# A change to a kernel

A Trainium2 kernel in Tile. Each change is traced through the code before it is run; then its result is given, and at the end why.

## The inputs

From the reference program:

~~~python
D_MODEL = 1024
BATCH = 1
SEQ = 1024
DEPTH = 1
D_MIX = D_MODEL
HEAD_DIM = 64
ATTN_WIDTH = D_MIX // 2
CONV_WIDTH = D_MIX - ATTN_WIDTH
N_HEADS = ATTN_WIDTH // HEAD_DIM
N_KV_HEADS = 2
GQA_GROUP = N_HEADS // N_KV_HEADS
KV_WIDTH = N_KV_HEADS * HEAD_DIM
N_CONV_GROUPS = CONV_WIDTH // HEAD_DIM
WINDOW = 128
CONV_K = 3
IN_WIDTH = ATTN_WIDTH + 2 * KV_WIDTH + 3 * CONV_WIDTH
N_KEYS = 128
N_EXPERTS = N_KEYS * N_KEYS
PEER_HEADS = 8
PEER_TOPK = 16
D_KEY = 256
D_HALF = D_KEY // 2
PEER_CHUNK = 128
EPS = 1e-6
NEG = -1e30
kernel_name = "hybrid_swa_sink_shortconv_peer_adaln"
_drawn_inputs = setup_inputs
def setup_inputs(seed: int = 0) -> dict:
    key = jax.random.key(seed)
    ks = jax.random.split(key, 20)
    D = D_MODEL
    f32 = jnp.float32
    return {
        "x": jax.random.normal(ks[0], (BATCH, SEQ, D), f32),
        "c": jax.random.normal(ks[1], (BATCH, D), f32),
        "w_ada": jax.random.normal(ks[2], (D, 6 * D), f32) * D ** -0.5,
        "b_ada": jax.random.normal(ks[3], (6 * D,), f32) * 0.02,
        "norm1_g": 1.0 + 0.02 * jax.random.normal(ks[4], (D,), f32),
        "w_in": jax.random.normal(ks[5], (D, IN_WIDTH), f32) * D ** -0.5,
        "b_in": jax.random.normal(ks[6], (IN_WIDTH,), f32) * 0.02,
        "attn_sinks": jax.random.normal(ks[7], (N_HEADS,), f32) * 0.5,
        "conv_w": jax.random.normal(ks[8], (CONV_K, CONV_WIDTH), f32) * CONV_K ** -0.5,
        "attn_out_g": 1.0 + 0.02 * jax.random.normal(ks[9], (ATTN_WIDTH,), f32),
        "conv_out_g": 1.0 + 0.02 * jax.random.normal(ks[10], (CONV_WIDTH,), f32),
        "w_out": jax.random.normal(ks[11], (D_MIX, D), f32) * D_MIX ** -0.5,
        "b_out": jax.random.normal(ks[12], (D,), f32) * 0.02,
        "norm2_g": 1.0 + 0.02 * jax.random.normal(ks[13], (D,), f32),
        "w_query": jax.random.normal(ks[14], (D, PEER_HEADS * D_KEY), f32) * D ** -0.5,
        "peer_keys1": jax.random.normal(ks[15], (PEER_HEADS, N_KEYS, D_HALF), f32) * D_HALF ** -0.5,
        "peer_keys2": jax.random.normal(ks[16], (PEER_HEADS, N_KEYS, D_HALF), f32) * D_HALF ** -0.5,
        "peer_u": jax.random.normal(ks[17], (N_EXPERTS, D), f32) * D ** -0.5,
        "peer_v": jax.random.normal(ks[18], (N_EXPERTS, D), f32) * PEER_HEADS ** -0.5,
        "final_g": 1.0 + 0.02 * jax.random.normal(ks[19], (D,), f32),
    }
def setup_inputs(seed=0):
    import zlib
    import numpy as np
    out = dict(_drawn_inputs(seed))
    spreads = {}
    factors = {'norm1_g': 2.99,
     'b_in': 2.671,
     'attn_sinks': 173.701,
     'attn_out_g': 14.636,
     'conv_out_g': 14.258,
     'b_out': 10.459,
     'norm2_g': 10.682,
     'final_g': 21.519}
    for name, (base, spread) in spreads.items():
        noise = np.random.default_rng([zlib.crc32(name.encode()), seed]).standard_normal(out[name].shape)
        drawn = base * np.exp(spread * noise) if base else spread * noise
        out[name] = __import__('jax').numpy.asarray(drawn.astype(out[name].dtype))
    for name, factor in factors.items():
        out[name] = (out[name] * factor).astype(out[name].dtype)
    return out
~~~

## The kernel

This version passes the check below. Parts that the changes do not touch are left out, as marked.

~~~python
from contextlib import ExitStack
from itertools import chain
import concourse.bass as bass
import concourse.tile as tile
from concourse import mybir
from concourse.masks import make_identity
from concourse._compat import with_exitstack
F32 = mybir.dt.float32
F32R = mybir.dt.float32r
BF16 = mybir.dt.bfloat16
I32 = mybir.dt.int32
U32 = mybir.dt.uint32
AF = mybir.ActivationFunctionType
ALU = mybir.AluOpType
PSUM = bass.MemoryType.PSUM
P = 128
T = 1024
D = 1024
NT = T // P
NC = D // P
NK = 128
EPS = 1e-6
NEG = -1e30
LOW = -3.0e38
SPARSE = [2, 6, 7]
DENSE = [0, 1, 3, 4, 5]
DENSE_CH = [(0, 3), (3, 2)]
GROUPS = [[0, 1, 2], [3, 4, 5], [6, 7]]
ND = len(DENSE)
WD = ND * P
TG = 32
NTG = WD // TG
CB = 4
SPREAD = 0.96
ROWS = (3, 7)
VRAW = 3
RATE_F = {("p", 1): 0.3, ("q", 1): 0.0, ("p", 2): 0.1, ("q", 2): 0.0}
RATE_G = {("p", 1): 0.65, ("q", 1): 0.0, ("p", 2): 1.25, ("q", 2): 0.4}
PACED = {mybir.EngineType.DVE, mybir.EngineType.Pool}
ORDERED = {mybir.EngineType.PE, mybir.EngineType.DVE, mybir.EngineType.Activation, mybir.EngineType.Pool, mybir.EngineType.SP}
V_BADA = 0
V_BIN = 48
V_N1 = 66
V_N2 = 74
V_MG = 82
V_CW = 90
V_C = 102
V_BO = 110
V_NCOL = 118
B_K = 4
class Beside:
    def __init__(self, gen):
        self.gen, self.due, self.done = gen, 0.0, 0
    def run(self, cost, rate):
        self.due += cost * rate
        while self.due >= 1.0 and self.gen is not None:
            self.due -= 1.0
            self.done += 1
            if next(self.gen, None) is None:
                self.gen = None
    def rest(self):
        while self.gen is not None:
            self.run(1.0, 1.0)
@with_exitstack
def block_kernel(
    ctx: ExitStack,
    tc: tile.TileContext,
    x: bass.AP,
    vecs: bass.AP,
    w_ada: bass.AP,
    b_ada: bass.AP,
    w_in: bass.AP,
    sinks: bass.AP,
    w_out: bass.AP,
    norm2_g: bass.AP,
# ... lines 76 to 82 left out
):
    nc = tc.nc
    cst = ctx.enter_context(tc.tile_pool(name="cst", bufs=1))
    dr = ctx.enter_context(tc.tile_pool(name="dr", bufs=1, space=bass.MemoryType.DRAM))
    ident = cst.tile([P, P], F32, name="ident")
    make_identity(nc, ident)
    eps = cst.tile([P, 1], F32, name="eps")
    nc.vector.memset(eps, EPS)
    vec = cst.tile([P, V_NCOL], F32, name="vec")
    nc.sync.dma_start(vec, vecs)
    sink = cst.tile([P, 8], F32, name="sink")
    nc.sync.dma_start(sink, sinks.partition_broadcast(P))
    sc = cst.tile([P, NC], F32, name="sc")
    nc.scalar.activation(sc, vec[:, V_C : V_C + NC], AF.Silu)
    acol = cst.tile([P, 48], F32, name="acol")
    A1 = cst.tile([P, NC], F32, name="A1")
    A2 = cst.tile([P, NC], F32, name="A2")
    gb = cst.tile([P, NC], F32, name="gb")
    zc = cst.tile([P, 4, 2], F32, name="zc")
    nc.vector.memset(zc, 0.0)
    hDH = cst.tile([P, NC, WD], F32R, name="hDH")
    hDL = cst.tile([P, NC, WD], F32R, name="hDL")
    x1_d = [dr.tile([P, D], F32, name=f"x1d{i}") for i in range(NT)]
    h2_d = {i: dr.tile([P, D], F32, name=f"h2d{i}") for i in SPARSE}
    a2_d = dr.tile([1, D], F32, name="a2_d")
    g2_d = dr.tile([1, D], F32, name="g2_d")
    s2_d = dr.tile([1, D], F32, name="s2_d")
    G_d = dr.tile([NTG, P, NK * TG], F32, name="G_d")
    idx = {}
    gates = {}
    def rms_rstd(srcs, dst, junk, name):
        n = len(srcs)
        ss = cst.tile([P, n], F32, tag="ss", name=f"ss_{name}", bufs=2)
        for i, s in enumerate(srcs):
            nc.scalar.activation(junk, s, AF.Square, accum_out=ss[:, i : i + 1])
        rt = cst.tile([P, n], F32, tag="rt", name=f"rt_{name}", bufs=2)
        nc.scalar.activation(rt, ss, AF.Sqrt, scale=1.0 / D, bias=eps)
        nc.vector.reciprocal(dst, rt)
    def top16(vals, v, ix):
        nc.vector.max(v[:, 0:8], vals)
        nc.vector.max_index(ix[:, 0:8], v[:, 0:8], vals)
        nc.vector.match_replace(vals, v[:, 0:8], vals, LOW)
        nc.vector.max(v[:, 8:16], vals)
        nc.vector.max_index(ix[:, 8:16], v[:, 8:16], vals)
    gp = ctx.enter_context(tc.tile_pool(name="gp", bufs=ROWS[0]))
    gs = ctx.enter_context(tc.tile_pool(name="gs", bufs=1))
    slx = ExitStack()
    with ExitStack() as fctx:
        sl_ = slx.enter_context(tc.tile_pool(name="sl", bufs=1, side="right"))
        fs = fctx.enter_context(tc.tile_pool(name="fs", bufs=1))
        pctx = ExitStack()
        ps_a = pctx.enter_context(tc.tile_pool(name="ps_a", bufs=4, space=PSUM, reuse_waits="tile"))
        ps_t = pctx.enter_context(tc.tile_pool(name="ps_t", bufs=4, space=PSUM, reuse_waits="tile"))
        def bank(which, name):
            return (ps_a if which == "a" else ps_t).tile([P, 512], F32, tag="b", name=name)
        NS = 1 + max(len(g) for g in GROUPS)
        kT = fs.tile([P, NS * P], F32, name="kT")
        vt = fs.tile([P, NS, P], F32, name="vt")
        mask = fs.tile([P, 2 * P], F32, name="mask")
# ... lines 142 to 148 left out
        sel = fs.tile([P, 7, 14], F32, name="sel")
# ... lines 150 to 153 left out
        selT = fs.tile([14, 7, P], F32, name="selT")
        for i in range(7):
            pt = bank("t", f"selT_ps{i}")
            nc.tensor.transpose(pt[:14, :P], sel[:, i, :], ident)
            nc.vector.tensor_copy(selT[:, i, :], pt[:14, :P])
        iota4 = sl_.tile([P, NK, 4], BF16, name="iota4")
        nc.gpsimd.iota(
            iota4, pattern=[[1, NK], [0, 4]], base=0, channel_multiplier=0, allow_small_or_imprecise_dtypes=True
        )
        class Weights:
            def __init__(self):
                self.src = [(w_in, k) for k in range(18)] + [(w_out, k) for k in range(NC)]
                self.src += [(w_query, k) for k in range(16)]
                self.src *= len(GROUPS)
                self.at, self.ready = 0, []
            def load(self):
# ... lines 170 to 174 left out
                raw = fs.tile([P, NC, P], F32, tag="wraw", name=f"raw_{name}", bufs=2)
                nc.sync.dma_start(raw.rearrange("p c j -> p (c j)"), dram[k])
                for q in range(2):
                    src = raw[:, q * (NC // 2) : (q + 1) * (NC // 2), :]
                    H = fs.tile([P, NC // 2, P], F32R, tag="wH", name=f"H_{name}_{q}", bufs=4)
                    L = fs.tile([P, NC // 2, P], F32R, tag="wL", name=f"L_{name}_{q}", bufs=4)
                    nc.scalar.copy(H, src)
                    nc.gpsimd.tensor_tensor(L, src, H.bitcast(F32), op=ALU.subtract)
                    self.ready.append((H, L))
            def take(self):
                if not self.ready:
                    self.load()
                hl = [self.ready.pop(0), self.ready.pop(0)]
                self.load()
                return hl
        weights = Weights()
        def fp_small(name):
            return cst.tile([P, 48], F32, tag="hc", name=name)
        class Front:
            def __init__(self, tiles, chunks, hH, hL, key):
                self.tiles, self.hH, self.hL, self.fp, self.key = tiles, hH, hL, None, key
                self.n = len(tiles)
                self.W = self.n * P
                self.chunks = [(a * P, n * P, a, n) for a, n in chunks]
                self.weights = weights
                self.cost = sum(24 * (w / 2350.0 + 0.014) for _, w, _, _ in self.chunks)
            def tmp(self, name):
                return self.fp.tile([P, self.W + 2], F32, tag="t", name=name, bufs=5)
            def sq(self, name):
                return self.fp.tile([P, 512], F32, tag="s", name=name, bufs=4)
            def big(self, name):
                return self.fp.tile([P, 8 * self.W], F32, tag="big", name=name, bufs=2)
            def lin(self, name):
                parts = self.weights.take()
                res = []
                for o, w, a, n in self.chunks:
                    ps = bank("a", f"lin_{self.key}{name}_{a}")
                    k = 0
                    for q, (H, L) in enumerate(parts):
                        for wt, h in ((H, self.hH), (H, self.hL), (L, self.hH)):
                            for c in range(NC // 2):
# ... lines 216 to 219 left out
                                k += 1
                    res.append((slice(o, o + w), ps[:, :w], a, n))
                return res
            def put(self, c, hf, o=0, beside=False):
                sl = slice(o, o + hf.shape[1])
                if c % 2 or beside:
                    nc.scalar.copy(self.hH[:, c, sl], hf)
                else:
                    nc.vector.tensor_copy(self.hH[:, c, sl], hf)
                sub = nc.gpsimd if beside else nc.vector
                sub.tensor_tensor(self.hL[:, c, sl], hf, self.hH[:, c, sl].bitcast(F32), op=ALU.subtract)
# ... lines 231 to 247 left out
            def rows_norm(self, dst, xb, rstd):
                for i in range(self.n):
                    if i % 2:
                        nc.vector.tensor_scalar(dst[:, i, :], xb[:, i, :], rstd[:, i : i + 1], None, op0=ALU.mult)
                    else:
                        nc.scalar.activation(dst[:, i, :], xb[:, i, :], AF.Copy, scale=rstd[:, i : i + 1])
            def first_norm(self, by=None, xb=None, hT=None):
                xb = (by or self).load_x(f"xa{self.key}", self, xb)
                yield
                rstd1 = cst.tile([P, self.n], F32, tag=f"rstd1_{self.n}", name=f"rstd1_{self.key}", bufs=2)
# ... lines 258 to 270 left out
            def put_all(self):
                for c in range(NC):
                    self.put(c, self.hT[:, c, :], 0, True)
            def load_x(self, name, of=None, xb=None):
                of = of or self
                if xb is None:
                    xb = self.big(f"{name}{self.key}")[:, : 8 * of.W].rearrange("p (a d) -> p a d", d=D)
                for j, i in enumerate(of.tiles):
                    nc.sync.dma_start(xb[:, j, :], x[i * P : (i + 1) * P, :])
                return xb
            def att_scores(self, j, qo):
# ... lines 282 to 286 left out
                def small(tag):
                    return cst.tile([P, 8], F32, tag=tag, name=f"{tag}{i}", bufs=2)
                mx = small("mx")
                S = []
# ... lines 291 to 336 left out
            def att_out(self, j, qo, S):
# ... lines 338 to 340 left out
                for kv in range(2):
                    for half in halves:
# ... lines 343 to 350 left out
                        pT = self.fp.tile([P, 512], F32, tag="pT", name=f"pTs{i}_{kv}{half}", bufs=2)
# ... lines 352 to 360 left out
            def head_norm(self, mixr, m0, m1):
# ... lines 362 to 386 left out
                hr = self.fp.tile([16, W], F32, tag="hr", name=f"hr{key}{m0}")
# ... lines 388 to 395 left out
            def run(self, prev=0, extra=None, modulate1=None, after=None):
# ... lines 397 to 484 left out
                ss8 = cst.tile([P, n, NC], F32, tag="ss8", name=f"ss8_{key}")
                for m in range(NC):
# ... lines 487 to 489 left out
                    for sl, ps, a, nn in res:
# ... lines 491 to 502 left out
                        for i in range(n):
                            junk = gs.tile([P, P], BF16, tag="junk", name=f"junk2{key}_{m}_{i}")
# ... lines 505 to 508 left out
                rstd2 = cst.tile([P, n], F32, tag="rstd2", name=f"rstd2_{key}")
                ss2 = cst.tile([P, n], F32, tag="ss2", name=f"ss2_{key}")
# ... lines 511 to 531 left out
                for hs in range(16):
                    for _ in range(0 if hs < 2 or hs == 15 else 2 if hs >= 9 else 1):
                        next(pre, None)
                    ky = fs.tile([P, P], F32, tag="key", name=f"key{key}_{hs}", bufs=2)
                    nc.sync.dma_start(ky, keysT[hs])
                    qq = self.tmp(f"qqs{key}_{hs}")
                    S = self.tmp(f"Sk{key}_{hs}")
# ... lines 539 to 556 left out
                    for j, i in enumerate(self.tiles):
                        if hs == 0:
                            tb[i] = sl_.tile([P, 2, 16, 8], BF16, tag="tb", name=f"tb{i}", bufs=ND)
                        if s == 0:
                            tvs[j] = sl_.tile([P, 2, 16], F32, tag=f"tv{j}", name=f"tv{i}_{h}", bufs=2)
                        ti = sl_.tile([P, 16], U32, tag="ti", name=f"ti{i}_{hs}", bufs=4)
# ... lines 563 to 568 left out
        def pairs_head(i, h, tv):
            if h == 0:
                scv[i] = sl_.tile([P, 8, 16], F32, tag="scv", name=f"scv{i}", bufs=ND)
                ci[i] = sl_.tile([P, 8, 16], U32, tag="ci", name=f"ci{i}", bufs=ND)
            cand = sl_.tile([P, 80], F32, tag="cand", name=f"cand{i}_{h}", bufs=2)
# ... lines 574 to 583 left out
        def select(i):
            sc_ = scv[i]
            if i in SPARSE:
                gt = cst.tile([P, P], F32, tag="gates", name=f"gates{i}", bufs=len(SPARSE))
            else:
                gt = sl_.tile([P, P], F32, tag="gatesd", name=f"gates{i}")
# ... lines 590 to 592 left out
            gsu = sl_.tile([P, 8], F32, tag="gs", name=f"gs{i}")
# ... lines 594 to 599 left out
            cu = sl_.tile([P, P], U32, tag="cu", name=f"cu{i}")
            nc.vector.tensor_copy(cu.rearrange("p (k h) -> p k h", h=8), ci[i].rearrange("p h k -> p k h"))
            t0 = sl_.tile([P, P], U32, tag="t0", name=f"t0_{i}")
            nc.vector.tensor_scalar(t0, cu, 56.0, None, op0=ALU.add)
            nc.vector.tensor_scalar(t0, t0, 3, None, op0=ALU.logical_shift_right)
            fa = sl_.tile([P, P], F32, tag="fa", name=f"fa{i}")
            nc.vector.tensor_scalar(fa, t0, 8.0, 0.0, op0=ALU.subtract, op1=ALU.max)
            t1 = sl_.tile([P, P], F32, tag="t1", name=f"t1_{i}")
            nc.vector.tensor_scalar(t1, cu, 72.0, 0.0, op0=ALU.subtract, op1=ALU.max)
            ca = sl_.tile([P, P], BF16, tag="ca", name=f"ca{i}")
# ... lines 610 to 614 left out
            cb = sl_.tile([P, P], BF16, tag="cb", name=f"cb{i}")
# ... lines 616 to 618 left out
            for s, cc in ((0, ca), (1, cb)):
                e = sl_.tile([P, P], F32, tag=f"e{s}", name=f"e{i}{s}")
                for q in range(2):
                    sl = slice(64 * q, 64 * q + 64)
                    eq = sl_.tile([P, 16, 64], BF16, tag="eq", name=f"eq{i}{s}{q}")
# ... lines 624 to 639 left out
        def ada_acc(fp, n):
            acc = fp.tile([P, 512], F32, tag="adaacc", name=f"adaacc{n}", bufs=2)
            for q in range(4):
                w = fp.tile([P, D], F32, tag="wada", name=f"wada{n}_{q}", bufs=6).rearrange("p (k f) -> p k f", k=2)
# ... lines 644 to 653 left out
        def ada_col(n, acc):
            pt = bank("t", f"ada_c{n}")
            for j in range(4):
                nc.tensor.matmul(pt[:, j : j + 1], acc[:, j * P : (j + 1) * P], ones[:, 0:1], start=True, stop=True)
            nc.vector.tensor_add(
                acol[:, 4 * n : 4 * n + 4], pt[:, 0:4], vec[:, V_BADA + 4 * n : V_BADA + 4 * n + 4]
            )
        def ada_row(fp, n, acc, dst):
            pb = bank("t", f"ada_b{n}")
            nc.tensor.matmul(pb, ones, acc, start=True, stop=True)
            nc.sync.dma_start(dst, b_ada[n * 512 : n * 512 + 512].partition_broadcast(P))
            nc.vector.tensor_add(dst, dst, pb)
        def modulate1(fp, at_two):
            for n in range(4):
                ada_col(n, ada_acc(fp, n))
                if n == 1:
                    at_two()
            nc.vector.scalar_tensor_tensor(
                A1, acol[:, 8:16], 1.0, vec[:, V_N1 : V_N1 + NC], op0=ALU.add, op1=ALU.mult
            )
        def ada_rest(fp, n):
# ... lines 675 to 678 left out
            if n == 5:
                nc.vector.tensor_mul(gb, acol[:, 16:24], vec[:, V_BO : V_BO + NC])
            elif n in (6, 7):
                r = fp.tile([P, 512], F32, tag="adar", name=f"adar{n}", bufs=2)
                ada_row(fp, n, acc, r)
                nc.sync.dma_start(s2_d[:, hs], r[0:1, :])
            elif n in (8, 9):
                r = fp.tile([P, 512], F32, tag="adar", name=f"adar{n}", bufs=2)
                ada_row(fp, n, acc, r)
                n2 = fp.tile([P, 512], F32, tag="adaacc", name=f"n2_{n}", bufs=2)
                nc.sync.dma_start(n2, norm2_g[hs].partition_broadcast(P))
                nc.vector.scalar_tensor_tensor(r, r, 1.0, n2, op0=ALU.add, op1=ALU.mult)
                nc.sync.dma_start(a2_d[:, hs], r[0:1, :])
                if n == 9:
                    nc.vector.scalar_tensor_tensor(
                        A2, acol[:, 32:40], 1.0, vec[:, V_N2 : V_N2 + NC], op0=ALU.add, op1=ALU.mult
                    )
            elif n >= 10:
                r = fp.tile([P, 512], F32, tag="adar", name=f"adar{n}", bufs=2)
                ada_row(fp, n, acc, r)
                nc.sync.dma_start(g2_d[:, hs], r[0:1, :])
        def dense_gates(gg, tiles):
            for i in tiles:
                yield from dense_gates1(gg, i)
        def dense_gates1(gg, i):
            e1, e2 = yield from select(i)
            pt = bank("t", f"eT{i}")
            for k, s in enumerate((e1, e2, gates[i])):
                nc.tensor.transpose(pt[:, k * P : (k + 1) * P], s, ident)
            eT = gg.tile([P, 2, P], BF16, tag="eT", name=f"eT{i}", bufs=1)
            gT = gg.tile([P, P], F32, tag="gT", name=f"gT{i}", bufs=1)
            nc.scalar.copy(eT.rearrange("p a b -> p (a b)"), pt[:, : 2 * P])
            nc.scalar.copy(gT, pt[:, 2 * P : 3 * P])
            tg0 = DENSE.index(i) * (P // TG)
            pend = []
            for tg in range(P // TG):
                stg = gg.tile([P, NK, TG], F32, tag="stg", name=f"stg{i}_{tg}", bufs=2)
                for q in range(TG // 4):
                    t0 = tg * TG + q * 4
                    oh2 = gg.tile([P, 4, NK], F32, tag="oh2", name=f"oh2_{i}_{t0}", bufs=3)
                    nc.vector.tensor_tensor(
                        oh2,
                        iota4.rearrange("p e t -> p t e"),
                        eT[:, 1, t0 : t0 + 4].unsqueeze(2).to_broadcast([P, 4, NK]),
                        op=ALU.is_equal,
                    )
                    oh1 = gg.tile([P, NK, 4], BF16, tag="oh1", name=f"oh1_{i}_{t0}", bufs=2)
                    nc.vector.tensor_tensor(
                        oh1, iota4, eT[:, 0, t0 : t0 + 4].unsqueeze(1).to_broadcast([P, NK, 4]), op=ALU.is_equal
                    )
                    og = gg.tile([P, 4, NK], F32, tag="og", name=f"og_{i}_{t0}", bufs=3)
                    if q % 3 == 2:
                        for k in range(4):
                            nc.scalar.activation(
                                og[:, k, :], oh1[:, :, k], AF.Copy, scale=gT[:, t0 + k : t0 + k + 1]
                            )
                    else:
                        nc.gpsimd.tensor_tensor(
                            og,
                            oh1.rearrange("p e t -> p t e"),
                            gT[:, t0 : t0 + 4].unsqueeze(2).to_broadcast([P, 4, NK]),
                            op=ALU.mult,
                        )
                    if pend:
                        pend.pop()()
                    def matmuls(oh2=oh2, og=og, stg=stg, tg=tg, q=q):
                        ps = bank("t", f"G{i}_{tg}_{q}")
                        for k in range(4):
                            nc.tensor.matmul(
                                ps[:, k * NK : (k + 1) * NK], oh2[:, k, :], og[:, k, :], start=True, stop=True
                            )
                        nc.scalar.copy(
                            stg[:, :, q * 4 : q * 4 + 4].rearrange("p e t -> p t e"),
                            ps.rearrange("p (t e) -> p t e", t=4),
                        )
                        if q == TG // 4 - 1:
                            nc.sync.dma_start(G_d[tg0 + tg], stg.rearrange("p e t -> p (e t)"))
                    pend.append(matmuls)
                    yield 1.2
            pend.pop()()
        rows_in = [gp] * ROWS[0]
        made = []
        def row(name):
            pool = rows_in[len(made) % len(rows_in)]
            made.append(name)
            return pool.tile([P, D], F32, tag="row", name=name, bufs=rows_in.count(pool))
        def finish(i, acc):
            def load(name, src):
                t = row(f"{name}{i}")
                nc.sync.dma_start(t, src)
                return t
            g2 = load("g2", g2_d[0].partition_broadcast(P))
            yield
            yield
# ... lines 773 to 778 left out
            nc.vector.tensor_tensor(acc, acc, xr, op=ALU.add)
            fg = load("fg", final_g.partition_broadcast(P))
            yield
            ss = cst.tile([P, 1], F32, tag="ssf", name=f"ssf{i}", bufs=2)
            nc.scalar.activation(xr, acc, AF.Square, accum_out=ss)
            nc.scalar.activation(ss, ss, AF.Sqrt, scale=1.0 / D, bias=eps)
            yield
            yield
            r = cst.tile([P, 1], F32, tag="rf", name=f"rf{i}", bufs=2)
            nc.vector.reciprocal(r, ss)
            nc.vector.scalar_tensor_tensor(xr, acc, r, fg, op0=ALU.mult, op1=ALU.mult)
            yield
            nc.sync.dma_start(out[i * P : (i + 1) * P, :], xr)
        def choose(i):
            e1, e2 = yield from select(i)
            ix = cst.tile([P, P], I32, tag="idx", name=f"idx{i}", bufs=len(SPARSE))
            nc.vector.scalar_tensor_tensor(ix, e1, 128.0, e2, op0=ALU.mult, op1=ALU.add)
            idx[i] = ix
        def sparse_experts():
            CH = 8
# ... lines 799 to 801 left out
            for i in SPARSE:
# ... lines 803 to 808 left out
                for c in range(nch):
                    last = order.index((i, "u", c * CH + CH - 1))
                    at.setdefault(last + (2 if c else 0), []).append(("gelu", i, c))
                    at.setdefault(last + (5 if c else 0), []).append(("gate", i, c))
                at.setdefault(last + 1, []).append(("fetch", after.get(i), 0))
                at.setdefault(last + 5, []).append(("h2", after.get(i), 0))
            rows, hs, h2, acc, av, wv = [], {}, {}, {}, {}, {}
            fin = []
            def do(what, i, c):
                sl = slice(c * CH, c * CH + CH)
                if what == "gelu":
                    nc.scalar.activation(wv[i][:, sl], av[i][:, sl], AF.Gelu)
                elif what == "gate":
                    nc.vector.tensor_tensor(wv[i][:, sl], wv[i][:, sl], gates[i][:, sl], op=ALU.mult)
                elif i in SPARSE and what == "fetch":
                    hs[i] = row(f"hs{i}")
                    nc.sync.dma_start(hs[i], h2_d[i])
                elif i in SPARSE and what == "h2":
                    h2[i] = ps_g.tile([P, D], F32, tag="h2", name=f"h2_{i}")
                    nc.scalar.copy(h2[i], hs[i])
            def gather(n):
                if n < len(order):
                    i, which, j = order[n]
                    t = row(f"{which}{i}_{j}")
                    nc.gpsimd.indirect_dma_start(
                        out=t,
                        out_offset=None,
                        in_=peer_u if which == "u" else peer_v,
                        in_offset=bass.IndirectOffsetOnAxis(ap=idx[i][:, j : j + 1], axis=0),
                    )
                    rows.append(t)
            yield from choose(SPARSE[0])
            do("fetch", SPARSE[0], 0)
            do("h2", SPARSE[0], 0)
            sent = 0
            for n, (i, which, j) in enumerate(order):
# ... lines 845 to 848 left out
                if which == "u":
                    if j == 0:
                        av[i] = gs.tile([P, P], F32, tag="av", name=f"av{i}", bufs=2)
                        wv[i] = gs.tile([P, P], F32, tag="wv", name=f"wv{i}", bufs=2)
# ... lines 853 to 855 left out
                elif j == 0:
                    acc[i] = ps_g.tile([P, D], F32, tag="acc", name=f"acc{i}")
                    nc.vector.tensor_scalar(acc[i], t, wv[i][:, 0:1], None, op0=ALU.mult)
                else:
                    nc.vector.scalar_tensor_tensor(
                        acc[i], t, wv[i][:, j : j + 1], acc[i], op0=ALU.mult, op1=ALU.add
                    )
                for what in at.get(n, ()):
                    do(*what)
                if which == "v" and j == P - 1:
                    fin.append(finish(i, acc[i]))
                elif fin and next(fin[0], 1) == 1:
                    fin.pop(0)
                yield 1.0
            for _ in fin[0]:
                yield 1.0
        def front(q, hH, hL):
            return Front(GROUPS[q], [(0, len(GROUPS[q]))], hH, hL, f"g{q}")
# ... lines 874 to 877 left out
        def norm_ahead(fr, by, xb, hT):
            yield from fr.first_norm(by, xb, hT)
            if xb is None:
                fr.put_all()
        with tc.tile_pool(name="f0", bufs=1) as f0:
            rest = [lambda n=n: ada_rest(f0, n) for n in range(4, 12)]
            fronts[0].fp = f0
            ones = f0.tile([P, P], F32, name="ones")
            nc.vector.memset(ones, 1.0)
            hT = f0.tile([P, NC, P], F32, name="hT0")
# ... lines 888 to 894 left out
        ps_g = ctx.enter_context(tc.tile_pool(name="ps_g", bufs=1, space=PSUM, reuse_waits="tile"))
        pctx = ExitStack()
        ps_a = pctx.enter_context(tc.tile_pool(name="ps_a2", bufs=2, space=PSUM, reuse_waits="tile"))
        ps_t = pctx.enter_context(tc.tile_pool(name="ps_t2", bufs=2, space=PSUM, reuse_waits="tile"))
        gg = fctx.enter_context(tc.tile_pool(name="gg", bufs=1, reuse_waits="tile", side="right"))
# ... lines 900 to 902 left out
        def ahead_of_last():
            gates_of.rest()
            st = gg.tile([P, NK, TG], F32, tag="stg", name="stg_x", bufs=2).rearrange("p a b -> p (a b)")
            xb = st[:, 0 : 2 * D].rearrange("p (a d) -> p a d", d=D)
            return norm_ahead(last, fronts[1], xb, st[:, 2 * D : 4 * D].rearrange("p (c t) -> p c t", c=NC))
        with tc.tile_pool(name="f1", bufs=1, reuse_waits="tile") as f1:
# ... lines 909 to 913 left out
        with tc.tile_pool(name="f2", bufs=1, reuse_waits="tile") as f2:
            last.hH = f2.tile([P, NC, 2 * P], F32R, name="hSH")
            last.hL = f2.tile([P, NC, 2 * P], F32R, name="hSL")
# ... lines 917 to 924 left out
    dp = ctx.enter_context(tc.tile_pool(name="dp", bufs=1, reuse_waits="tile"))
    ps_d = ctx.enter_context(tc.tile_pool(name="ps_d", bufs=2, space=PSUM, reuse_waits="tile"))
    ps_v = ctx.enter_context(tc.tile_pool(name="ps_v", bufs=2, space=PSUM, reuse_waits="tile"))
    rows_in += [dp] * (ROWS[1] - ROWS[0])
    accs = []
    def dense_experts():
# ... lines 931 to 933 left out
        Wp = {}
        Vp = {}
        Gt = {}
        def load_G(k, q):
            if q == 0:
                Gt[k] = dp.tile([P, NTG, CB * TG], F32, tag="G", name=f"Gb{k}", bufs=2)
            n = NTG // CB
            nc.sync.dma_start(
                Gt[k][:, q * n : (q + 1) * n, :],
                G_d.rearrange("g p f -> p g f")[:, q * n : (q + 1) * n, k * CB * TG : (k + 1) * CB * TG],
            )
        def fetch_U(b):
            raw = dp.tile([P, NC, P], F32, tag="U", name=f"U{b}", bufs=2)
            nc.sync.dma_start(raw.rearrange("p c j -> p (c j)"), peer_uT[b])
            Ur[b] = raw
        def split_U(b, part):
            if part == 0:
                H = dp.tile([P, NC, P], F32R, tag="UH", name=f"UH{b}", bufs=2)
                nc.scalar.copy(H, Ur[b])
                Up[b] = [H]
            else:
                L = dp.tile([P, NC, P], F32R, tag="UL", name=f"UL{b}", bufs=2)
                nc.gpsimd.tensor_tensor(L, Ur.pop(b), Up[b][0].bitcast(F32), op=ALU.subtract)
                Up[b].append(L)
        def fetch_V(b, hf):
            raw = dp.tile([P, 512], F32, tag="V", name=f"V{b}_{hf}", bufs=VRAW)
            nc.sync.dma_start(raw, peer_v[b * P : (b + 1) * P, hf * 512 : hf * 512 + 512])
            Vr[b, hf] = raw
        def split_V(v, part):
            b, hf = v
            if part == 0:
                H = dp.tile([P, 512], F32R, tag="VH", name=f"VH{b}_{hf}", bufs=2 * CB)
                nc.scalar.copy(H, Vr[v])
                Vp[v] = [H]
            else:
                L = dp.tile([P, 512], F32R, tag="VL", name=f"VL{b}_{hf}", bufs=2 * CB)
                nc.gpsimd.tensor_tensor(L, Vr.pop(v), Vp[v][0].bitcast(F32), op=ALU.subtract)
                Vp[v].append(L)
        def A(b):
            UH, UL = Up.pop(b)
            w = dp.tile([P, WD], F32, tag="W", name=f"W{b}", bufs=2)
            for a, n in DENSE_CH:
                sl = slice(a * P, (a + n) * P)
                ps = ps_d.tile([P, 512], F32, tag="a", name=f"A{b}_{a}")
                k = 0
                for u, h in ((UH, hDH), (UH, hDL), (UL, hDH)):
                    for c in range(NC):
                        nc.tensor.matmul(
                            ps[:, : n * P], u[:, c, :], h[:, c, sl], start=(k == 0), stop=(k == 3 * NC - 1)
                        )
                        k += 1
                nc.scalar.activation(w[:, sl], ps[:, : n * P], AF.Gelu)
                yield n * 24 * (P / 2350.0 + 0.005)
            def weigh():
                g = Gt[b // CB][:, :, (b % CB) * TG : (b % CB + 1) * TG]
                w3 = w.rearrange("p (g t) -> p g t", t=TG)
                nc.vector.tensor_tensor(w3, w3, g, op=ALU.mult)
            def high():
                H = dp.tile([P, WD], F32R, tag="WH", name=f"WH{b}", bufs=CB + 1)
                nc.scalar.copy(H, w)
                Wp[b] = [H]
            def low():
                L = dp.tile([P, WD], F32R, tag="WL", name=f"WL{b}", bufs=CB + 1)
                nc.vector.tensor_tensor(L, w, Wp[b][0].bitcast(F32), op=ALU.subtract)
                Wp[b].append(L)
            posts.extend([weigh, high, low])
        def V(k, hf, t):
            hs = slice(hf * 512, hf * 512 + 512)
            ts_ = slice(t * P, (t + 1) * P)
            ps = ps_v.tile([P, 512], F32, tag="v", name=f"V{k}_{hf}_{t}")
            n = 0
            for b in range(k * CB, (k + 1) * CB):
                WH, WL = Wp[b]
                VH, VL = Vp[b, hf]
                for w, v in ((WH, VH), (WH, VL), (WL, VH)):
                    nc.tensor.matmul(ps, w[:, ts_], v, start=(n == 0), stop=(n == 3 * CB - 1))
                    n += 1
            def post():
                if k == 0:
                    nc.vector.tensor_copy(accs[0][:, t, hs], ps)
                else:
                    nc.vector.tensor_tensor(accs[0][:, t, hs], accs[0][:, t, hs], ps, op=ALU.add)
                if k + 1 == nk:
                    end_half(t, hf)
            posts.append(post)
        nk = NK // CB
        seq = [("A", b) for b in range(CB)]
        for k in range(nk):
            if k + 1 < nk:
                seq.append(("A", (k + 1) * CB))
            if k + 1 < nk:
                seq += [("V", k, hf, t) for hf in range(2) for t in range(ND)]
            else:
                seq += [("V", k, hf, t) for t in range(ND) for hf in range(2)]
            if k + 1 < nk:
                seq += [("A", b) for b in range((k + 1) * CB + 1, (k + 2) * CB)]
        todo = [(b, hf) for hf in range(2) for b in range(CB)]
        ahead = iter([(b, hf) for k in range(nk) for hf in range(2) for b in range(k * CB, (k + 1) * CB)])
        posts, fins, shared = [], [], []
        def load_ends():
            gather.rest()
            for name, src in (("g2", g2_d[0]), ("fg", final_g)):
                r = dp.tile([P, NC, P], F32, tag="U", name=name, bufs=2).rearrange("p c j -> p (c j)")
                nc.sync.dma_start(r, src.partition_broadcast(P))
                shared.append(r)
            for i in DENSE:
                xr = row(f"xr{i}")
                nc.sync.dma_start(xr, x1_d[i])
                ss = cst.tile([P, 2], F32, tag="sse", name=f"sse{i}", bufs=2)
                shared.append((xr, ss))
        def end_half(t, hf):
            hs = slice(hf * 512, hf * 512 + 512)
            a = accs[0][:, t, hs]
            xr, ss = shared[2 + t]
            nc.vector.tensor_tensor(a, a, shared[0][:, hs], op=ALU.mult)
            nc.vector.tensor_tensor(a, a, xr[:, hs], op=ALU.add)
            nc.scalar.activation(xr[:, hs], a, AF.Square, accum_out=ss[:, hf : hf + 1])
        def end_tile(t):
            i = DENSE[t]
            xr, ss = shared[2 + t]
            nc.vector.tensor_tensor(ss[:, 0:1], ss[:, 0:1], ss[:, 1:2], op=ALU.add)
            nc.scalar.activation(ss[:, 0:1], ss[:, 0:1], AF.Sqrt, scale=1.0 / D, bias=eps)
            yield
            nc.vector.reciprocal(ss[:, 1:2], ss[:, 0:1])
            for hs in (slice(0, 512), slice(512, 1024)):
                nc.vector.scalar_tensor_tensor(
                    xr[:, hs], accs[0][:, t, hs], ss[:, 1:2], shared[1][:, hs], op0=ALU.mult, op1=ALU.mult
                )
                nc.sync.dma_start(out[i * P : (i + 1) * P, hs], xr[:, hs])
        def fetch_next():
            v = next(ahead, None)
            if v is not None:
                fetch_V(*v)
        fetch_U(0)
        fetch_U(1)
        for q in range(CB):
            load_G(0, q)
        for _ in range(VRAW):
            fetch_next()
        split_U(0, 0)
        split_U(0, 1)
        for u in seq:
            isA = u[0] == "A"
            vs = [todo.pop(0) for _ in range(min(2 if isA else 1, len(todo)))]
            old = posts[:]
            posts.clear()
            if isA:
                b = u[1]
                if old:
                    old.pop(0)()
                if b + 1 < NK:
                    split_U(b + 1, 0)
                for v in vs:
                    split_V(v, 0)
                if b // CB + 1 < nk:
                    load_G(b // CB + 1, b % CB)
                if old:
                    old.pop(0)()
                for q, cost in enumerate(A(b)):
                    if q == 0:
                        if b + 1 < NK:
                            split_U(b + 1, 1)
                        if b + 2 < NK:
                            fetch_U(b + 2)
                        if old:
                            old.pop(0)()
                    else:
                        for v in vs:
                            split_V(v, 1)
                            fetch_next()
                    yield cost
            else:
                _, k, hf, t = u
                if k + 1 == nk and hf == t == 0:
                    load_ends()
                last = (k + 1) * CB - 1
                if last not in Wp:
                    while old:
# ... lines 1112 to 1115 left out
                for p in old[:2]:
                    p()
                yield 1.3
                for p in old[2:]:
                    p()
                for v in vs:
                    split_V(v, 1)
                    fetch_next()
                for f in fins[:]:
                    if next(f, 1) == 1:
                        fins.remove(f)
                if k + 1 == nk and hf == 0 and t > 0:
                    fins.append(end_tile(t - 1))
                if t == ND - 1 and k + 1 < nk:
                    todo += [(b, hf) for b in range((k + 1) * CB, (k + 2) * CB)]
                yield 1.3
        while posts:
            posts.pop(0)()
        fins.append(end_tile(ND - 1))
        for f in fins:
            for _ in f:
                pass
    left = len(SPARSE) * 256 + 14 - gather.done
    total = NK * (7.3 + 2.6 * 2 * ND / CB) * SPREAD
    with tc.manual_schedule(engines=ORDERED):
        for n, cost in enumerate(dense_experts()):
            for _ in range(0 if n < 1 or n > 8 else 2 if n < 8 else 9):
                next(chosen, None)
            if n == 8:
                slx.close()
                ap = ctx.enter_context(tc.tile_pool(name="ap", bufs=1, reuse_waits="tile", side="right"))
                accs.append(ap.tile([P, ND, D], F32, name="acc_d"))
# ... lines 1148 to 1150 left out
def _layout(inp):
    import numpy as np
    a = {k: np.asarray(v) for k, v in inp.items()}
    def cols(v):
        return v.reshape(-1, P).T
# ... lines 1156 to 1158 left out
    for cb in range(4):
        for base in (1280, 1792, 768):
            order.append(base + P * cb + np.arange(P))
    inp_ = np.concatenate(order)
    def blocks(w):
        return w.reshape(NC, P, -1, P).transpose(2, 1, 0, 3).reshape(-1, P, NC * P)
    mg = np.concatenate([a["attn_out_g"], a["conv_out_g"]])[mixp]
    cw = a["conv_w"].reshape(3, 4, P).transpose(2, 1, 0).reshape(P, 12)
    vecs = np.concatenate(
        [
            cols(a["b_ada"]),
# ... lines 1170 to 1180 left out
    return {
        "x": a["x"][0],
        "vecs": vecs,
        "w_ada": a["w_ada"].reshape(NC, P, 12, 512).transpose(2, 1, 0, 3),
        "b_ada": a["b_ada"],
        "w_in": blocks(a["w_in"][:, inp_]),
        "sinks": a["attn_sinks"],
        "w_out": blocks(a["w_out"][mixp]),
        "norm2_g": a["norm2_g"],
        "w_query": blocks(a["w_query"]),
        "keysT": keys.reshape(16, P, P).transpose(0, 2, 1),
        "peer_u": a["peer_u"],
        "peer_uT": a["peer_u"].reshape(NK, P, NC, P).transpose(0, 3, 2, 1).reshape(NK, P, NC * P),
        "peer_v": a["peer_v"],
        "final_g": a["final_g"],
    }
def kernel(**inputs):
# ... lines 1198 to 1203 left out
    for name, v in _layout(inputs).items():
        v = np.ascontiguousarray(v)
        arrays[f"in_{name}_dram"] = v
        args.append(
            nc.dram_tensor(f"in_{name}_dram", v.shape, mybir.dt.from_np(v.dtype), kind="ExternalInput").ap()
        )
    args.append(nc.dram_tensor("out_0_dram", (T, D), F32, kind="ExternalOutput").ap())
# ... lines 1211 to 1215 left out
~~~

## The check

Each version is built for the chip and then run in the instruction-level simulator with its race detector on. The run must end, and the outputs must be finite and agree with the reference within bounds. A version can fail by a data race, a semaphore race, a deadlock, NaN or inf, wrong values, a read of memory that it has not written, or a refusal by the build. The simulator fills memory that was never written with NaN and refuses most reads of bytes that still belong to an earlier tile. Tile gives a tile its slot at its first write; tiles of one tag take their slots in the order in which the code first writes them, while other ready work may be reordered; a deadlock over slots is found when the kernel is built.

## Change 1, to the kernel above

~~~diff
--- before.py
+++ after.py
@@ -31,6 +31,7 @@
 TG = 32
 NTG = WD // TG
 CB = 4
+GB = 2
 SPREAD = 0.96
 ROWS = (3, 7)
 VRAW = 3
@@ -84,16 +85,8 @@
     nc = tc.nc
     cst = ctx.enter_context(tc.tile_pool(name="cst", bufs=1))
     dr = ctx.enter_context(tc.tile_pool(name="dr", bufs=1, space=bass.MemoryType.DRAM))
-    ident = cst.tile([P, P], F32, name="ident")
-    make_identity(nc, ident)
     eps = cst.tile([P, 1], F32, name="eps")
     nc.vector.memset(eps, EPS)
-    vec = cst.tile([P, V_NCOL], F32, name="vec")
-    nc.sync.dma_start(vec, vecs)
-    sink = cst.tile([P, 8], F32, name="sink")
-    nc.sync.dma_start(sink, sinks.partition_broadcast(P))
-    sc = cst.tile([P, NC], F32, name="sc")
-    nc.scalar.activation(sc, vec[:, V_C : V_C + NC], AF.Silu)
     acol = cst.tile([P, 48], F32, name="acol")
     A1 = cst.tile([P, NC], F32, name="A1")
     A2 = cst.tile([P, NC], F32, name="A2")
@@ -107,7 +100,7 @@
     a2_d = dr.tile([1, D], F32, name="a2_d")
     g2_d = dr.tile([1, D], F32, name="g2_d")
     s2_d = dr.tile([1, D], F32, name="s2_d")
-    G_d = dr.tile([NTG, P, NK * TG], F32, name="G_d")
+    G_d = dr.tile([NK // GB, P, NTG, GB * TG], F32, name="G_d")
     idx = {}
     gates = {}
     def rms_rstd(srcs, dst, junk, name):
@@ -130,6 +123,14 @@
     with ExitStack() as fctx:
         sl_ = slx.enter_context(tc.tile_pool(name="sl", bufs=1, side="right"))
         fs = fctx.enter_context(tc.tile_pool(name="fs", bufs=1))
+        ident = fs.tile([P, P], F32, name="ident")
+        make_identity(nc, ident)
+        vec = fs.tile([P, V_NCOL], F32, name="vec")
+        nc.sync.dma_start(vec, vecs)
+        sink = fs.tile([P, 8], F32, name="sink")
+        nc.sync.dma_start(sink, sinks.partition_broadcast(P))
+        sc = fs.tile([P, NC], F32, name="sc")
+        nc.scalar.activation(sc, vec[:, V_C : V_C + NC], AF.Silu)
         pctx = ExitStack()
         ps_a = pctx.enter_context(tc.tile_pool(name="ps_a", bufs=4, space=PSUM, reuse_waits="tile"))
         ps_t = pctx.enter_context(tc.tile_pool(name="ps_t", bufs=4, space=PSUM, reuse_waits="tile"))
@@ -752,7 +753,10 @@
                             ps.rearrange("p (t e) -> p t e", t=4),
                         )
                         if q == TG // 4 - 1:
-                            nc.sync.dma_start(G_d[tg0 + tg], stg.rearrange("p e t -> p (e t)"))
+                            nc.scalar.dma_start(
+                                G_d.rearrange("b p g f -> p g b f")[:, tg0 + tg],
+                                stg.rearrange("p (b e) t -> p b (e t)", e=GB),
+                            )
                     pend.append(matmuls)
                     yield 1.2
             pend.pop()()
@@ -934,14 +938,10 @@
         Wp = {}
         Vp = {}
         Gt = {}
-        def load_G(k, q):
-            if q == 0:
-                Gt[k] = dp.tile([P, NTG, CB * TG], F32, tag="G", name=f"Gb{k}", bufs=2)
-            n = NTG // CB
-            nc.sync.dma_start(
-                Gt[k][:, q * n : (q + 1) * n, :],
-                G_d.rearrange("g p f -> p g f")[:, q * n : (q + 1) * n, k * CB * TG : (k + 1) * CB * TG],
-            )
+        def load_G(j):
+            if j < NK // GB:
+                Gt[j] = dp.tile([P, NTG, GB * TG], F32, tag="G", name=f"Gb{j}", bufs=2)
+                nc.sync.dma_start(Gt[j], G_d[j])
         def fetch_U(b):
             raw = dp.tile([P, NC, P], F32, tag="U", name=f"U{b}", bufs=2)
             nc.sync.dma_start(raw.rearrange("p c j -> p (c j)"), peer_uT[b])
@@ -952,7 +952,7 @@
                 nc.scalar.copy(H, Ur[b])
                 Up[b] = [H]
             else:
-                L = dp.tile([P, NC, P], F32R, tag="UL", name=f"UL{b}", bufs=2)
+                L = dp.tile([P, NC, P], F32R, tag="UL", name=f"UL{b}")
                 nc.gpsimd.tensor_tensor(L, Ur.pop(b), Up[b][0].bitcast(F32), op=ALU.subtract)
                 Up[b].append(L)
         def fetch_V(b, hf):
@@ -985,15 +985,17 @@
                 nc.scalar.activation(w[:, sl], ps[:, : n * P], AF.Gelu)
                 yield n * 24 * (P / 2350.0 + 0.005)
             def weigh():
-                g = Gt[b // CB][:, :, (b % CB) * TG : (b % CB + 1) * TG]
+                g = Gt[b // GB][:, :, (b % GB) * TG : (b % GB + 1) * TG]
                 w3 = w.rearrange("p (g t) -> p g t", t=TG)
                 nc.vector.tensor_tensor(w3, w3, g, op=ALU.mult)
+                if b % GB == GB - 1:
+                    load_G(b // GB + 2)
             def high():
-                H = dp.tile([P, WD], F32R, tag="WH", name=f"WH{b}", bufs=CB + 1)
+                H = dp.tile([P, WD], F32R, tag="WH", name=f"WH{b}", bufs=2 * CB)
                 nc.scalar.copy(H, w)
                 Wp[b] = [H]
             def low():
-                L = dp.tile([P, WD], F32R, tag="WL", name=f"WL{b}", bufs=CB + 1)
+                L = dp.tile([P, WD], F32R, tag="WL", name=f"WL{b}", bufs=2 * CB)
                 nc.vector.tensor_tensor(L, w, Wp[b][0].bitcast(F32), op=ALU.subtract)
                 Wp[b].append(L)
             posts.extend([weigh, high, low])
@@ -1019,14 +1021,11 @@
         nk = NK // CB
         seq = [("A", b) for b in range(CB)]
         for k in range(nk):
-            if k + 1 < nk:
-                seq.append(("A", (k + 1) * CB))
-            if k + 1 < nk:
-                seq += [("V", k, hf, t) for hf in range(2) for t in range(ND)]
-            else:
-                seq += [("V", k, hf, t) for t in range(ND) for hf in range(2)]
-            if k + 1 < nk:
-                seq += [("A", b) for b in range((k + 1) * CB + 1, (k + 2) * CB)]
+            vu = [("V", k, hf, t) for hf in range(2) for t in range(ND)]
+            for q in range(CB):
+                if k + 1 < nk:
+                    seq.append(("A", (k + 1) * CB + q))
+                seq += vu[q * 2 * ND // CB : (q + 1) * 2 * ND // CB]
         todo = [(b, hf) for hf in range(2) for b in range(CB)]
         ahead = iter([(b, hf) for k in range(nk) for hf in range(2) for b in range(k * CB, (k + 1) * CB)])
         posts, fins, shared = [], [], []
@@ -1039,7 +1038,7 @@
             for i in DENSE:
                 xr = row(f"xr{i}")
                 nc.sync.dma_start(xr, x1_d[i])
-                ss = cst.tile([P, 2], F32, tag="sse", name=f"sse{i}", bufs=2)
+                ss = cst.tile([P, 2], F32, tag="sse", name=f"sse{i}", bufs=ND)
                 shared.append((xr, ss))
         def end_half(t, hf):
             hs = slice(hf * 512, hf * 512 + 512)
@@ -1066,13 +1065,13 @@
                 fetch_V(*v)
         fetch_U(0)
         fetch_U(1)
-        for q in range(CB):
-            load_G(0, q)
+        for j in range(2):
+            load_G(j)
         for _ in range(VRAW):
             fetch_next()
         split_U(0, 0)
         split_U(0, 1)
-        for u in seq:
+        for n, u in enumerate(seq):
             isA = u[0] == "A"
             vs = [todo.pop(0) for _ in range(min(2 if isA else 1, len(todo)))]
             old = posts[:]
@@ -1085,19 +1084,17 @@
                     split_U(b + 1, 0)
                 for v in vs:
                     split_V(v, 0)
-                if b // CB + 1 < nk:
-                    load_G(b // CB + 1, b % CB)
                 if old:
                     old.pop(0)()
                 for q, cost in enumerate(A(b)):
                     if q == 0:
-                        if b + 1 < NK:
-                            split_U(b + 1, 1)
                         if b + 2 < NK:
                             fetch_U(b + 2)
                         if old:
                             old.pop(0)()
                     else:
+                        if seq[n + 1][0] == "A":
+                            split_U(b + 1, 1)
                         for v in vs:
                             split_V(v, 1)
                             fetch_next()
@@ -1116,6 +1113,10 @@
                 for p in old[:2]:
                     p()
                 yield 1.3
+                if seq[n - 1][0] == "A":
+                    b = seq[n - 1][1] + 1
+                    if b < NK:
+                        split_U(b, 1)
                 for p in old[2:]:
                     p()
                 for v in vs:
@@ -1124,7 +1125,7 @@
                 for f in fins[:]:
                     if next(f, 1) == 1:
                         fins.remove(f)
-                if k + 1 == nk and hf == 0 and t > 0:
+                if k + 1 == nk and hf == 1 and t > 0:
                     fins.append(end_tile(t - 1))
                 if t == ND - 1 and k + 1 < nk:
                     todo += [(b, hf) for b in range((k + 1) * CB, (k + 2) * CB)]
~~~

### Trace

1. The hunks, in order.
- `GB = 2` is a new constant.
- `ident`, `vec`, `sink` and `sc` leave `cst` and are made in `fs`, with the same writes.
- `G_d` goes from `[NTG, P, NK*TG]` to `[64, 128, 20, 64]`.
- The `stg` store moves to `nc.scalar.dma_start`, with a strided destination.
- `load_G(j)` loads one `G_d[j]` into tag `G` (2 slots of 5120 B). It is called twice at the start, then from `weigh`.
- Tag `UL` falls to the pool's `bufs=1`. Tags `WH`/`WL` go from 5 to 8 slots. `sse` goes from 2 to 5.
- `seq` interleaves A and V units. The last block runs hf outermost.
- `split_U(b+1, 1)` moves to the end of an A unit, or into the V unit after it.
- `end_tile(t-1)` is appended at `hf == 1`.

2. Lifetime of the moved tiles. `fs` closes with `fctx`, before `dp` opens. Does a later phase read any of them? The printed readers are `selT`, `ada_col`, `modulate1`, `ada_rest` and `dense_gates1`, all used with `ps_t` or `f0` inside `fctx`. The dense phase still runs `choose`, hence `select`, and part of `select` is left out. Its printed lines use `cu`, `iota4`, `scv` and `ci` from `sl_`, and no bank; the PE transposes with `ident` stand in `dense_gates1`, outside it. `eps`, `A1`, `A2`, `gb` and `acol` stay in `cst`. Inside `fs`, `make_identity`, the two DMAs and the Silu precede `selT`, the first printed reader. No printed stale read exists; the rest of `select` and `finish` is left out.

3. Store and load of G. Source: `stg.rearrange("p (b e) t -> p b (e t)", e=GB)` is [128, 64, 64], and e (step 32) and t (step 1) merge into one run of 64. Destination: `"b p g f -> p g b f"` indexed `[:, tg0 + tg]` is [128, 64, 64] as well, with the last step 1. Partitions stay in dim 0, as the Trainium skill's SBUF page requires. Runs are 256 B; 128×64 = 8192 of them over 16 engines is 512 each, under the 65,535 limit the skill's DMA page gives. F32 to F32, so HWDGE from ACT is legal. tg0 + tg runs 0..19 and fills all of dim g.

4. Values. The element at (b, p, g, e·32+t) is the gate of expert block 2b+e at token g·32+t. `load_G(j)` fetches `G_d[j]`, [128, 20, 64], into the same shape. `weigh` takes `Gt[b // GB][:, :, (b % GB)*TG : ...]`: for b=5, tile 2, columns 32..63, which is e=1, block 5. That matches.

5. Slots of G. Loads 0 and 1 fill both. `weigh(1)` issues its multiply, then `load_G(2)`, which takes slot 0; its last reader, `weigh(1)`, has just been written. `weigh(2)` reads tile 1's... correction: block 2 belongs to tile 1, loaded at the start, and block 4 to tile 2, loaded at `weigh(1)`. At b=127, `load_G(65)` fails `j < 64`, so nothing is loaded. Each G DMA on SP waits only on work emitted earlier.

6. The unit list. `q*10//4` gives 0, 2, 5, 7, 10. So: A0 A1 A2 A3, then A4 VV, A5 VVV, A6 VV, A7 VVV, A8 VV and so on; k=31 is ten V units. The last A, A127, is followed by three V units of k=30, so `seq[n + 1]` always exists, and `seq[n - 1]` in a V unit is at least index 4.

7. UL with one slot. Could `split_U(b+1, 1)` be written ahead of A(b)'s reads of UL(b)? In an A unit it sits in the `else` branch, q=1, reached after the second chunk's matmuls. After A4 it comes in the V unit, past the first `yield 1.3`. Both are later than every UL(b) read, so the GpSimd write waits on PE work already issued. Is it early enough? A0 writes UL1, A3 writes UL4 (next unit is A4), the V after A4 writes UL5, and the V after A126 writes UL127. At A127, b=128 is excluded. Each `Up.pop(b)` finds two entries. `fetch_U(b+2)` takes U(b)'s slot, freed by `split_U(b, 1)` one A earlier. No cycle.

8. Wp. During V(0) blocks 0..3 are held while 4..7 are made: eight, equal to `2 * CB`. `low(7)` runs in the first V after A7. `high(8)` runs in V(1,0,0), taking slot 0, last read by V(0,1,4), already emitted. For V(0,0,0), A4's unit pops all three posts of A3, so 3 is in `Wp`. For V(1,0,0), 7 is there. The body of `if last not in Wp` is left out, but it is not needed on these trips.

9. V operands. `todo` starts with 8, and A0..A3 take two each. At V(0,0,4) four hf-0 entries of block 1 are added; A6 takes 2 and the two V units one each. At V(0,1,4) the hf-1 entries come; A8 and its two V units take them, while V(1,1,0) is the sixth V. For k=31 the first four V units take one each, and the sixth is the first reader. VH/VL slots are reused in the same order, (k,hf) by (k+1,hf), after its last V. `ahead` yields the same order, and each split fetches one more, so three raw tiles suffice.

10. Posts and PSUM. Each `ps_v` post runs in the unit after its V, or in the A unit between, so two slots never wait on unwritten work. `w` has two slots and each `low` precedes the next-but-one A. `accs` is appended at n=8, the first yield of A4; the nine earlier yields are unchanged, and the first post comes later.

11. The tail. `load_ends` runs at V(31,0,0). `end_half(t,0)` for all five t precedes hf 1, so five `ss` are live together: `bufs=ND` covers them. Five `xr` rows sit in seven row slots. At V(31,1,t) the post of (31,1,t-1) runs in `old[:2]`, then `end_tile(t-1)` is appended; both halves are done. `end_tile(4)` follows the drained posts. `xr[:, hs]` is overwritten by Square only after the add has read that half.

12. Space. Dense phase: WH/WL +6×2560 = 15360; G −10240; UL −4096; `sse` +96 if padded to 32 B; the moved tiles −(512+480+32+32) = −1056. Net +64 B. Front phase: +96 B. The total cannot be formed from printed lines; the growth is small.

13. ACT issues the `stg` DMA right after its own copy into `stg`. Issue order would not cover that, but the dependency is on the tile, so a wait on the copy's completion is generated; the slot's next write waits for the DMA.

14. Weighing. No fault was found. The riskiest access is the single `UL` slot, closed by the placement of `split_U(b + 1, 1)` after both chunks of A(b). What remains is the 64 to 96 B of space and the left-out lines. The forecast is a pass.

Verdict before the run: it passes the check (chance of passing: 86 in 100).

### Result

The version passed the check. It also gave the right result on a Trainium2 chip.

## Why change 1 passed

A near version deadlocked:

~~~text
DeadlockException: Deadlock detected!
Tile sse3_29587 (needed by I-29674, InstActivation from kernel.py::1049) is waiting for a slot of tag 'sse' of pool 'cst' (bufs=2); all of that tag's slots are held by sse0_29581, sse1_29584.
Tile V31_1_4_29771 (needed by I-29772, InstMatmult from kernel.py::1011) is waiting for a slot of tag 'v' of pool 'ps_v' (bufs=2); all of that tag's slots are held by V31_1_2_29728, V31_1_3_29747.
If the tiles on a line above must be live at the same time, raise bufs= for their tag or give some of them another tag.
  line 1212, in kernel: with _tile.TileContext(nc, schedule_with_timeline_sim=True) as tc:
~~~

From that version to this one:

~~~diff
--- before.py
+++ after.py
@@ -1039,5 +1039,5 @@
                 xr = row(f"xr{i}")
                 nc.sync.dma_start(xr, x1_d[i])
-                ss = cst.tile([P, 2], F32, tag="sse", name=f"sse{i}", bufs=2)
+                ss = cst.tile([P, 2], F32, tag="sse", name=f"sse{i}", bufs=ND)
                 shared.append((xr, ss))
         def end_half(t, hf):
~~~

The easiest place to break is the tail. Hunk 9 replaces `for t in range(ND) for hf in range(2)` with hf outermost for the last block, so `end_half(t, 0)` first writes `ss` for all five tiles. Hunk 14 appends `end_tile(t - 1)` only at `hf == 1`. Five `sse` tiles are therefore live before the first is released; `bufs=ND`, with `ND` = 5, holds them.

The near version, with `bufs=2`, shows the rest. `sse0` and `sse1` hold both slots and the Square for `sse3`, I-29674, waits on ACT. The two holders are released by `end_tile`, whose Sqrt stands later on the same ordered engine. Likely, DVE then stops at `end_tile`'s add, which needs `ss[:, 1:2]` from a Square behind I-29674. So the posts of `V31_1_2` and `V31_1_3` never free their banks and `V31_1_4` has none.

In the kernel before the change two slots sufficed because `t` was outermost: tile t had both halves and its `end_tile` before tile t+2 needed a slot.

The deciding rule, from the message: tiles live at the same time need as many slots under their tag. That five are live comes from the code. The near version gave no program.

The trace in hindsight. The forecast was right. Step 11 decided it: "five `ss` are live together: `bufs=ND` covers them", which is what the near version's message shows from the other side.

Step 10 is false in "the nine earlier yields are unchanged": A0 to A3 yield twice each, so eight yields (n = 0 to 7) precede n == 8. Step 2 is false in naming `iota4` among the printed lines of `select`: it is printed only where it is made and in `dense_gates1`.

Step 14 ranked the `UL` slot as riskiest; the pass clears it, but no run shown undoes the placement of `split_U(b + 1, 1)`. Step 2 rested partly on the left-out lines of `select` and `finish`, and step 12 on an unformed total; the pass settles both: nothing stale was read and the space sufficed.

To carry over. When a loop order is turned so that one half of every tile comes before the other half, count the small per-tile accumulators live between the halves and compare that with `bufs` of their tag, following the releases on the ordered engines.
